# A change to a kernel

A Trainium2 kernel in raw Bass. Each change is traced through the code before it is run; then its result is given, and at the end why.

## The inputs

From the reference program:

~~~python
D_MODEL = 1024
BATCH = 1
SEQ = 1024
DEPTH = 2
QBLOCK = 128
WINDOW = 128
EPS = 1e-6
ROPE_THETA = 10000.0
MLA_HEADS = D_MODEL // 128
MLA_Q_RANK = D_MODEL // 4
MLA_KV_RANK = D_MODEL // 8
MLA_NOPE = 64
MLA_ROPE = 32
MLA_V = 64
SWA_HEADS = D_MODEL // 128
SWA_KV_HEADS = SWA_HEADS // 4
SWA_HEAD_DIM = 64
FOX_HEADS = D_MODEL // 64
FOX_HEAD_DIM = 64
FOX_WIDTH = FOX_HEADS * FOX_HEAD_DIM
FORGET_BIAS_INIT = 2.0
EVEN_WIDTH = MLA_HEADS * MLA_V + SWA_HEADS * SWA_HEAD_DIM
EVEN_SPLITS = (MLA_Q_RANK, MLA_KV_RANK, MLA_ROPE, SWA_HEADS * SWA_HEAD_DIM,
               SWA_KV_HEADS * SWA_HEAD_DIM, SWA_KV_HEADS * SWA_HEAD_DIM, EVEN_WIDTH)
ODD_SPLITS = (FOX_WIDTH, FOX_WIDTH, FOX_WIDTH, FOX_HEADS, FOX_WIDTH)
N_EVEN = (DEPTH + 1) // 2
N_ODD = DEPTH // 2
DEPTH_2 = 1
MIX_WIDTH = D_MODEL
MLSTM_WIDTH = D_MODEL // 2
MLSTM_HEADS = 4
MLSTM_HEAD_DIM = MLSTM_WIDTH // MLSTM_HEADS
CHUNK = 64
CONV_WIDTH = 4
POOL_WIDTH = MIX_WIDTH - MLSTM_WIDTH
MEM_LEN = 256
def setup_inputs(seed=0):
    out = dict(first_inputs(seed))
    for name, value in second_inputs(seed + 1).items():
        if name != "x":
            out[name + "_2"] = value
    return out
def setup_inputs(seed=0):
    import zlib
    import numpy as np
    out = dict(_drawn_inputs(seed))
    spreads = {}
    factors = {'e_g_in': 3.056,
     'e_g_q_a': 8.0,
     'e_g_kv_a': 8.0,
     'e_sinks': 36.514,
     'b_i_2': 64.0,
     'head_norm_g_2': 4.912,
     'router_bias_2': 2.912,
     'ln_moe_b_2': 2.853,
     'o_g_in': 8.0,
     'o_b_f': 5.364,
     'pool_scale_2': 3.677}
    for name, (base, spread) in spreads.items():
        noise = np.random.default_rng([zlib.crc32(name.encode()), seed]).standard_normal(out[name].shape)
        drawn = base * np.exp(spread * noise) if base else spread * noise
        out[name] = __import__('jax').numpy.asarray(drawn.astype(out[name].dtype))
    for name, factor in factors.items():
        out[name] = (out[name] * factor).astype(out[name].dtype)
    return out
~~~

## The kernel

This version passes the check below. Parts that the changes do not touch are left out, as marked.

~~~python
from contextlib import ExitStack
import concourse.bass as bass
from concourse import mybir
F32 = mybir.dt.float32
BF16 = mybir.dt.bfloat16
I32 = mybir.dt.int32
U32 = mybir.dt.uint32
ALU = mybir.AluOpType
ACT = mybir.ActivationFunctionType
AXX = mybir.AxisListType.X
MUL, ADD, SUB, MAX, MIN = ALU.mult, ALU.add, ALU.subtract, ALU.max, ALU.min
S = 1024
D = 1024
# ... lines 14 to 42 left out
KW = 256
class Event:
    def __init__(self, sem, base=0):
        self.sem, self.base, self.n = sem, base, 0
# ... lines 47 to 60 left out
    def wait_ge(self, event, value):
        if value > self.seen.get(id(event), 0):
            self.eng.wait_ge(event.sem, event.base + value)
            self.seen[id(event)] = value
class Chain:
    def __init__(self, eng, sem):
        self.eng, self.sem, self.n = eng, sem, 0
# ... lines 68 to 72 left out
def program(nc, x, positions, e_g_in, e_w_in, e_g_q_a, e_w_q_up, e_g_kv_a, e_w_kv_up, e_sinks, e_w_out,
# ... lines 74 to 78 left out
    with ctx:
# ... lines 80 to 86 left out
        identn = ctx.enter_context(nc.sbuf_tensor("identn", [128, 128], BF16))
# ... lines 88 to 103 left out
        HT = area(32 * KW).rearrange("p (k s) -> p k s", k=8)
        OT = area(32 * KW).rearrange("p (k s) -> p k s", k=8)
        WR = [area(16 * KW) for _ in range(4)]
        X0 = top[0]
        XB = [area(4 * KW) for _ in range(3)]
# ... lines 109 to 115 left out
        def bank(b, n=1):
            return PS[:, 512 * b:512 * (b + n)]
        def cols(buf, t):
            return buf[:, :, 128 * t:128 * t + 128]
        def tiled(buf, k):
            return buf.rearrange("p (k c) -> p k c", k=k)
# ... lines 122 to 127 left out
        def mm(o, a, b, start, stop):
            return pe.matmul(o, a, b, start=start, stop=stop)
# ... lines 130 to 141 left out
        wqk, wkv = tiled(w1[:, 0:1536], 2), w1[:, 1536:2560]
        w_g1 = tiled(weights("gates of mla", 2, 1), 8)
# ... lines 144 to 148 left out
        fw = [tiled(weights(f"fox {p}", (1, 3)[p % 2], 4), 8) for p in range(8)]
# ... lines 150 to 161 left out
        V = Waits(vec)
        C = Waits(act)
        P = Waits(pe)
        G = Waits(pool)
        Y = Waits(sync)
# ... lines 167 to 200 left out
        CQT, CKVT, KPT = OT[:, 6:8, :], w1[:, 3072:4096], OT[0:32, 4, :]
        snk = stats(8)
        ent = [stats(4) for _ in range(3)]
        an2 = [stats(8) for _ in range(3)]
# ... lines 205 to 216 left out
        def sp_entry():
# ... lines 218 to 230 left out
            for a in range(2):
                sync.dma_start(wkv[:, 512 * a:512 * a + 512].rearrange("p (h c) -> p h c", h=8),
                               up[a]).then_inc(d_w[1].sem, 16)
            load_k(w_g1, wi[:, 1184:1696], d_w[2])
# ... lines 235 to 291 left out
        def pe_entry():
            P.wait_ge(d_c, 16)
            P.wait_ge(const_done, 3)
            for i in range(NT + 2):
# ... lines 296 to 300 left out
                if 1 <= i <= NT:
# ... lines 302 to 307 left out
                    for k in range(NK):
                        m = mm(bank(6 + t % 2)[:, 0:416], HT[:, k, 128 * t:128 * t + 128], wA[:, k, :], k == 0, k == 7)
# ... lines 310 to 323 left out
        def act_entry():
# ... lines 325 to 327 left out
            for i in range(NT + 2):
# ... lines 329 to 336 left out
                if i < NT:
                    C.wait_ge(x_turned, 2 * i + 1)
                    act.activation(HT[:, 0:4, 128 * i:128 * i + 128], tiled(bank(4), 4), ACT.Copy).then_inc(ht_a.sem, 1)
# ... lines 340 to 347 left out
        def dve_entry():
# ... lines 349 to 353 left out
            for i in range(NT + 3):
# ... lines 355 to 363 left out
                if i < NT:
                    V.wait_ge(x_turned, 2 * i + 2)
                    vec.tensor_copy(HT[:, 4:8, 128 * i:128 * i + 128], tiled(bank(5), 4)).then_inc(ht_v.sem, 1)
                if i >= 3:
# ... lines 368 to 371 left out
                    vec.tensor_copy(CKVT[:, 128 * t:128 * t + 128], tb[:, 256:384])
# ... lines 373 to 389 left out
                    s = ent[(i + 1) % 3]
                    G.wait_ge(eps_done, i + 2)
                    root(s[:, 2:3], s[:, 1:2]).then_inc(pow_done.sem, 1)
                if i >= 2:
                    s = an2[(i - 2) % 3]
                    G.wait_ge(lat_eps, i - 1)
                    root(s[:, 4:6], s[:, 2:4]).then_inc(lat_root.sem, 1)
        QT8 = tiled(scr(0, 8192), 8)
        KA = [scr(32 + 4 * i, 1024) for i in range(4)]
        QTOK = [scr(48, 1024), scr(52, 1024)]
        q_proj, v_out, q_roped = event("q_projected"), event("q_and_v_out"), event("q_roped")
        q_turned, qt_a, qt_v = event("q_turned"), event("q_turned_by_act"), event("q_turned_by_dve")
        kpe_done = event("k_rope_copied")
        for e in (q_proj, v_out, q_roped, qt_a, qt_v):
            e.block(NT)
        q_turned.block(2 * NT)
        kpe_done.block(4)
        queries_over = over(v_out, qt_a, qt_v, kpe_done, q_turned)
        def pe_queries():
            meet(P, entry_over)
            landed(P, "up")
            for i in range(NT + 1):
                if i < NT:
                    P.wait_ge(v_out, i - 1)
                    sb, gb = bank(2 * (i % 2), 2), bank(6 + i % 2)
                    for n in range(2):
                        for k in range(2):
                            mm(sb[:, 512 * n:512 * n + 384], CQT[:, k, 128 * i:128 * i + 128],
                               wqk[:, k, 384 * n:384 * n + 384], k == 0, k == 1)
# ... lines 419 to 426 stand in the diff
                    P.wait_ge(qt_a, t)
                    P.wait_ge(qt_v, t)
                    for half in range(2):
                        tb = bank(4 + half)
                        for j in range(4):
                            h = 4 * half + j
                            m = tr(tb[0:96, 128 * j:128 * j + 128], QTOK[t % 2][:, 96 * h:96 * h + 96])
                        m.then_inc(q_turned.sem, 1)
        def act_queries():
            meet(C, entry_over)
            for i in range(NT + 1):
                if i < NT:
                    C.wait_ge(q_proj, i + 1)
                    C.wait_ge(q_turned, 2 * i - 2)
                    sb, gb, qt = bank(2 * (i % 2), 2), bank(6 + i % 2), QTOK[i % 2]
                    for n in range(2):
                        act.activation(qt[:, 384 * n:384 * n + 384], sb[:, 512 * n:512 * n + 384], ACT.Copy, scale=MSC)
                    act.activation(VM[:, i, :], gb, ACT.Copy, scale=0.5).then_inc(v_out.sem, 1)
                if i >= 1:
                    t = i - 1
                    C.wait_ge(q_turned, 2 * t + 1)
                    act.activation(QT8[0:96, 0:4, 128 * t:128 * t + 128], tiled(bank(4)[0:96, :], 4),
                                   ACT.Copy).then_inc(qt_a.sem, 1)
        def dve_queries():
            meet(V, entry_over)
            for i in range(NT + 1):
                if i < NT:
                    V.wait_ge(v_out, i + 1)
                    q3 = tiled(QTOK[i % 2][:, 0:768], 8)[:, :, 64:96]
# ... lines 456 to 472 left out
        at8 = [stats(8) for _ in range(6)]
        s_done, mx_done, ex_done = event("scores"), event("row_max"), event("exponentials")
        p_turned, pt_a, pt_v = event("weights_turned"), event("turned_weights_by_act"), event("turned_weights_by_dve")
        pv_done, gr_done, og_done = event("weighted_values"), event("gates_by_sums"), event("gated")
        f_pe, f_a, gate_done = event("filler_projected"), event("filler_out"), event("gate_ready")
        class Pairs:
            def __init__(self, pairs, units, gates, weights, turned_weights, gates_by_sums, gates_turned):
# ... lines 480 to 483 left out
                self.pv, self.og, self.gr = pv_done.block(2 * pairs), og_done.block(2 * pairs), gr_done.block(self.n)
# ... lines 485 to 494 left out
                self.f, self.fa = f_pe.block(units * pairs), f_a.block(units * pairs)
                self.g = gate_done.block(gates * pairs)
# ... lines 497 to 522 left out
        def turned_out(st, eng, i, h):
            t, m = i % 8, i % 4
            for c in range(1 + t // 4):
                key = ("p", i, h, c)
                if st.by_act(key) == (eng is C):
# ... lines 528 to 531 left out
        def pe_pairs(st, scores, values, filler):
            for s in range(st.n + 2):
                if s < st.n:
                    scores(s)
                if s >= 2 and (s - 2) % 4 == 3:
                    g = (s - 2) // 4
                    p, last = g // 2, 4 * (g % 2) + 3
                    P.wait_ge(og_done, st.og + g)
# ... lines 540 to 560 left out
        def act_pairs(st, exponentials, filler):
            for s in range(st.n + 1):
                if s < st.n:
                    exponentials(s)
                if s >= 1:
                    for dst, src in turned_out(st, C, s - 1, 0):
                        act.activation(dst, src, ACT.Copy).then_inc(pt_a.sem, 1)
                filler(s)
                if s >= 1:
                    for dst, src in turned_out(st, C, s - 1, 1):
                        act.activation(dst, src, ACT.Copy).then_inc(pt_a.sem, 1)
                    if s % 4 == 0 and st.by_act(("o", s // 4 - 1)):
                        st.turned(C, ("o", s // 4 - 1))
                        C.wait_ge(og_done, st.og + s // 4 - 1)
                        act.activation(st.GRT, bank(5), ACT.Copy).then_inc(pt_a.sem, 1)
        def dve_pairs(st, largest, gate, gate_ready, filler):
            for s in range(st.n + 2):
                if s < st.n:
                    largest(s)
                if 1 <= s <= st.n:
# ... lines 581 to 584 left out
                    V.wait_ge(gate_done, gate_ready(p, t))
                    if i >= 4:
                        st.turned(V, ("o", i // 4 - 1))
                    vs.done()
                    vec.tensor_tensor(tiled(st.GR[:, i % 4, :], 2), tiled(gate(p, t), 2),
                                      a8[:, 4:6].rearrange("p (h c) -> p h c", c=1).to_broadcast([128, 2, 64]),
                                      MUL).then_inc(gr_done.sem, 1)
                if s >= 2 and (s - 2) % 4 == 3:
                    g = (s - 2) // 4
                    V.wait_ge(pv_done, st.pv + g + 1)
                    st.emptied(V, ("o", g))
                    vec.tensor_tensor(OT[:, g // 2, 512 * (g % 2):512 * (g % 2) + 512], bank(6), st.GRT, MUL).then_inc(og_done.sem, 1)
                if 1 <= s <= st.n:
                    for h in range(2):
                        for dst, src in turned_out(st, V, s - 1, h):
                            vec.tensor_copy(dst, src).then_inc(pt_v.sem, 1)
                    if s % 4 == 0 and not st.by_act(("o", s // 4 - 1)):
                        st.turned(V, ("o", s // 4 - 1))
                        V.wait_ge(og_done, st.og + s // 4 - 1)
                        vec.tensor_copy(st.GRT, bank(4)).then_inc(pt_v.sem, 1)
                filler(s)
        OG = [stats(128) for _ in range(2)]
        GE = [XB[2][:, 0:256], XB[2][:, 256:512]]
        def act_gate(src, u, free):
            C.wait_ge(gate_done, free)
            act.activation(GE[u % 2][:, 0:128], src, ACT.Tanh, scale=0.5).then_inc(f_a.sem, 1)
        def dve_gate(dst, src, u, f):
            V.wait_ge(f_a, f)
            vec.scalar_tensor_tensor(dst, GE[u % 2][:, 0:128], 1.0, src, ADD, MUL).then_inc(gate_done.sem, 1)
        GT = [tiled(XB[0], 8), tiled(XB[1], 8)]
        PM = [scr(48, 1024), scr(52, 1024), scr(56, 1024)]
# ... lines 616 to 660 stand in the diff
                    m = act.activation(KA[2 * (q % 2) + h][0:64, 512 * n:512 * n + 512], zb[64 * h:64 * h + 64, :], ACT.Copy)
                m.then_inc(f_a.sem, 1)
# ... lines 663 to 683 stand in the diff
                for b in range(0, n, 512):
                    w = min(512, n - b)
                    mm(sc[:, b:b + w], QT8[0:96, 2 * p + h, 128 * t:128 * t + 128], KA[2 * (p % 2) + h][0:96, b:b + w], True,
# ... lines 687 to 697 stand in the diff
            for h in range(2):
                C.wait_ge(mx_done, mla.mx + 2 * s + h + 1)
                if 2 * s + h >= 3:
                    i, h_ = divmod(2 * s + h - 3, 2)
                    mla.turned(C, ("p", i, h_, i % 8 // 4))
                act.activation(mla.weights(s, h)[:, 0:n], bank(2 * h, 2)[:, 0:n], ACT.Exp, bias=a8[:, h:h + 1],
# ... lines 704 to 711 stand in the diff
            for h in range(2):
                V.wait_ge(s_done, mla.s + 2 * s + h + 1)
# ... lines 714 to 721 stand in the diff
        QS = [scr(12, 1024), scr(16, 1024)]
        SW = [scr(20 + 2 * i, 512) for i in range(4)]
        PW = [scr(28 + 2 * i, 512) for i in range(4)]
        DM = CST[:, C_DM:C_DM + 256]
        sw_added, sw_max, sw_exp = event("window_masked"), event("window_max"), event("window_exponentials")
        sw_turned, sw_out, sw_pv, sw_gated = event("window_turned"), event("window_turned_out"), event("window_values"), event("window_gated")
        ws_done = event("window_scores")
        for e in (sw_added, sw_max, sw_exp, sw_pv, sw_gated, ws_done):
            e.block(32)
        sw_turned.block(64)
        sw_out.block(64)
        swa_f, swa_fa, swa_g = f_pe.block(50), f_a.block(50), gate_done.block(32)
        swa_over = over(sw_gated, sw_out, f_a, gate_done, sw_turned, sw_pv)
        def pe_swa_filler(u, b, free):
            P.wait_ge(f_a, swa_fa + free)
            q, j = (u - 10) // 10, u % 10
            if free > 10:
                P.wait_ge(gate_done, swa_g + 8 * ((free - 10) // 10) + max((free - 10) % 10 - 2, 0))
            if u < 2:
                for k in range(NK):
                    m = mm(bank(b), w_skv[:, k, 0:128], HT[:, k, 512 * u:512 * u + 512], k == 0, k == 7)
            elif u < 10:
                t = u - 2
                for k in range(NK):
                    m = mm(bank(b)[:, 0:128], HT[:, k, 128 * t:128 * t + 128], w_skv[:, k, 128:256], k == 0, k == 7)
            elif j < 2:
                landed(P, "queries of swa")
                for k in range(NK):
                    m = mm(bank(b), w_sq[:, k, 128 * q:128 * q + 128], HT[:, k, 512 * j:512 * j + 512], k == 0, k == 7)
            else:
                t = j - 2
                landed(P, "gates of swa")
                for k in range(NK):
                    m = mm(bank(b)[:, 0:128], HT[:, k, 128 * t:128 * t + 128], w_g2[:, k, 128 * q:128 * q + 128], k == 0, k == 7)
            m.then_inc(f_pe.sem, 1)
        def act_swa_filler(u, b):
            C.wait_ge(f_pe, swa_f + u + 1)
            q, j = (u - 10) // 10, u % 10
            if u < 2:
# ... lines 761 to 764 left out
                m.then_inc(f_a.sem, 1)
            elif u < 10:
                act.activation(VS[:, u - 2, :], bank(b)[:, 0:128], ACT.Copy, scale=0.5).then_inc(f_a.sem, 1)
            elif j < 2:
                C.wait_ge(ws_done, 8 * (q - 1))
                act.activation(QS[q % 2][:, 512 * j:512 * j + 512], bank(b), ACT.Copy, scale=0.125).then_inc(f_a.sem, 1)
# ... lines 771 to 773 left out
        def dve_swa_filler(u, b):
            q, j = (u - 10) // 10, u % 10
            if u >= 10 and j >= 2:
                V.wait_ge(sw_gated, 8 * (q - 1))
                dve_gate(GT[q % 2][:, j - 2, :], bank(b)[:, 0:128], 8 * q + j - 2, swa_fa + u + 1)
# ... lines 779 to 789 left out
        def pe_swa():
# ... lines 791 to 794 left out
            for s in range(32 + 3):
                if s < 32:
# ... lines 797 to 801 left out
                    P.wait_ge(f_a, swa_fa + 10 + 10 * p + 2)
# ... lines 803 to 818 left out
                if 2 <= s <= 33:
# ... lines 820 to 824 left out
                    P.wait_ge(gate_done, swa_g + 8)
# ... lines 826 to 869 left out
        def dve_swa():
# ... lines 871 to 873 left out
            for s in range(32 + 2):
# ... lines 875 to 900 left out
                if s >= 2:
# ... lines 902 to 905 left out
                    V.wait_ge(gate_done, swa_g + 8 * p + t + 1)
# ... lines 907 to 909 left out
                    for h in range(2):
                        m = vec.scalar_tensor_tensor(OG[i % 2][:, 64 * h:64 * h + 64], bank(6)[:, 64 * h:64 * h + 64],
                                                     a8[:, 6 + h:7 + h], GT[p % 2][:, t, 64 * h:64 * h + 64], MUL, MUL)
# ... lines 913 to 915 left out
        def sp_window():
            wi = e_w_in[0]
            Y.wait_ge(f_pe, swa_f)
            load_k(w_skv, wi[:, 928:1184], d_w[1])
            load_k(w_g2, wi[:, 1696:2208], d_w[2])
            Y.wait_ge(pv_done, mla.pv + 8)
            load_k(w_sq, wi[:, 416:928], d_w[0])
            load_k(w_o1[0], e_w_out[0][:, 0:512], d_w[3])
            Y.wait_ge(f_pe, swa_f + 50)
# ... lines 925 to 939 left out
        def pe_out(st, w, names, before, more=None, ahead=None):
# ... lines 941 to 943 left out
            for i in range(NT + 2):
# ... lines 945 to 951 left out
                elif i == NT and ahead is not None:
# ... lines 953 to 958 left out
                if i >= 2 and more is not None:
# ... lines 960 to 962 left out
        def act_turned(st, t):
            C.wait_ge(x_turned, st.turn + 2 * t + 1)
            act.activation(HT[:, 0:4, 128 * t:128 * t + 128], tiled(bank(4), 4), ACT.Copy).then_inc(ht_a.sem, 1)
        def dve_turned(st, t):
            V.wait_ge(x_turned, st.turn + 2 * t + 2)
            vec.tensor_copy(HT[:, 4:8, 128 * t:128 * t + 128], tiled(bank(5), 4)).then_inc(ht_v.sem, 1)
        def act_out_rms(st, before, stored):
            meet(C, before)
            for i in range(NT + 1):
                if i < NT:
                    C.wait_ge(res_done, st.res + i + 1)
                    C.wait_ge(x_turned, st.turn + 2 * i - 2)
                    if stored is not None and i >= 2:
# ... lines 976 to 1027 left out
        PF = [scr(48, 1024), scr(52, 1024), XB[0], XB[1]]
        LC, NLC = XB[0], XB[1]
        bfc = stats(1)
        d_wf, d_bf = event("forget_weights_landed"), event("forget_bias_landed")
        wf_zero = event("gate_weights_zeroed")
        d_aug = [event(f"decay_rows_landed_{i}") for i in range(4)]
        ff_proj, ff_biased, ff_exp, decay_done = event("forget_projected"), event("forget_biased"), event("forget_exp"), event("decay_summed")
        for d in d_aug[0:2]:
            d.block(32 * 4)
        d_decays = d_aug[2]
        d_decays.block(16)
        d_aug[3].block(0)
        fox = Pairs(8, 8, 4, lambda i, h: PF[2 * (i % 2) + h], [tiled(WR[0], 8), tiled(WR[2], 8)], tiled(scr(56, 512), 4), scr(58, 512))
        fox_over = over(og_done, pt_a, pt_v, f_a, gate_done, p_turned, pv_done)
        def load_fox(p):
            wo_ = o_w_in[0]
            for j, at in enumerate((0, 1024, 2048, 3088)):
                load_k(fw[p][:, :, 128 * j:128 * j + 128], wo_[:, at + 128 * p:at + 128 * p + 128], d_w[(1, 3)[p % 2]])
        def load_decays(p):
            for h in range(2):
                load(NB[p % 2][:, h, :], row(decays[2 * p + h]), d_aug[p % 2])
        def sp_fox_first():
            load(WF[:, :, 0:16], o_w_in[0][:, 3072:3088].rearrange("(k p) c -> p k c", p=128), d_wf)
            load(bfc[0:16, :], o_b_f[0].rearrange("(p a) -> p a", a=1), d_bf)
            load_fox(0)
        def sp_fox():
            Y.wait_ge(proj_done, out1.proj + NT)
            load_fox(1)
            Y.wait_ge(decay_done, 2)
            sync.dma_start(decays, LC[0:16, :]).then_inc(d_decays.sem, 16)
            Y.wait_ge(d_decays, 16)
# ... lines 1059 to 1065 stand in the diff
                    Y.wait_ge(mx_done, fox.mx + 16 * p)
                    load_decays(p + 1)
# ... lines 1068 to 1076 stand in the diff
            m.then_inc(ff_proj.sem, 1)
        def pe_fox_ahead():
            P.wait_ge(ht_a, out1.a + 4)
# ... lines 1080 to 1090 stand in the diff
                for half in range(2):
                    t = 2 * (j - 4) + half
                    for k in range(NK):
# ... lines 1094 to 1105 stand in the diff
            else:
                t, z3 = 2 * (j - 4), tiled(zb, 2)
                C.wait_ge(pv_done, fox.pv + 2 * (q - 1))
# ... lines 1109 to 1125 stand in the diff
                for h in range(2):
                    mm(bank(2 * h, 2)[:, b:b + w], QF[p % 2][64 * h:64 * h + 64, 128 * t:128 * t + 128],
                       KF[p % 2][64 * h:64 * h + 64, b:b + w], True, b + w != n)
# ... lines 1129 to 1151 stand in the diff
                C.wait_ge(mx_done, fox.mx + 2 * s + h + 1)
                w = fox.weights(s, h)[:, 0:n]
                act.activation(w, w, ACT.Exp, bias=a8[:, h:h + 1], scale=-1.0, accum_out=a8[:, 2 + h:3 + h]).then_inc(ex_done.sem, 1)
        def act_fox():
            meet(C, out1_over)
            C.wait_ge(ff_biased, 3)
# ... lines 1158 to 1168 stand in the diff
            for h in range(2):
                V.wait_ge(s_done, fox.s + 2 * s + h + 1)
                if s >= 2:
                    fox.turned(V, ("p", s - 2, h, (s - 2) % 8 // 4))
                vec.tensor_tensor_reduce(fox.weights(s, h)[:, 0:n], NB[p % 2][:, h, 0:n], bank(2 * h, 2)[:, 0:n], 1.0, BIG,
                                         ADD, MIN, a8[:, h:h + 1]).then_inc(mx_done.sem, 1)
        def dve_fox():
            meet(V, out1_over)
            stored_all(V)
            V.wait_ge(d_bf, 16)
            for n in range(2):
                V.wait_ge(ff_proj, n + 1)
                vec.tensor_scalar(LC[0:16, 512 * n:512 * n + 512], bank(6 + n)[0:16, :], bfc[0:16, :], None,
                                  ADD).then_inc(ff_biased.sem, 1)
            V.wait_ge(ff_biased, 2)
            lf, e, zz = LC[0:16, :], NLC[0:16, :], XB[2][0:16, :]
            vec.scalar_tensor_tensor(e, lf, -1.0, lf, MUL, MAX).then_inc(ff_biased.sem, 1)
            vs(vec.memset(zz, 1.0))
            V.wait_ge(ff_exp, 1)
            vs(vec.scalar_tensor_tensor(lf, lf, 0.0, e, MIN, SUB))
# ... lines 1189 to 1199 stand in the diff
        s_out2 = [d.block(16 * 4) for d in d_sn]
        x2_stored = over(*d_sn)
        out2_over = over(res_done, xn_done, ht_a, ht_v, x_turned, proj_done)
        def sp_out2():
            meet(Y, fox_over)
            stored_all(Y)
            load(GN_O, row(g_final), d_g)
            for t in range(3):
                load_tile(x1, t, out2)
            sp_mixer_first()
            for t in range(NT):
                Y.wait_ge(xn_done, out2.xn + t + 1)
                sync.dma_start(x2[128 * t:128 * t + 128, :], XN[t % 2]).then_inc(d_sn[t % 2].sem, 16)
                if t + 3 < NT:
                    load_tile(x1, t + 3, out2)
        f_v = event("filler_out_by_dve")
        class Units:
            def __init__(self, order):
                self.order = order
                self.of = {}
                n = {"a": 0, "v": 0}
                for i, (key, eng) in enumerate(order):
                    self.of[key] = (i, eng, n[eng])
                    n[eng] += 1
                self.p, self.a, self.v = f_pe.block(len(order)), f_a.block(n["a"]), f_v.block(n["v"])
            def bank(self, key):
                return bank(6 + self.of[key][0] % 2)
            def free(self, key):
                i = self.of[key][0]
# ... lines 1229 to 1231 left out
            def emptied(self, eng, key):
                _, by, n = self.of[key]
                if by == "a":
                    eng.wait_ge(f_a, self.a + n + 1)
                else:
                    eng.wait_ge(f_v, self.v + n + 1)
            def made(self, eng, key):
                eng.wait_ge(f_pe, self.p + self.of[key][0] + 1)
        XW = A[:, X0:X0 + 12 * KW]
        CV = [(OT[:, 4, :], OT[:, 5, :]), (scr(4.5, 1024), scr(8.5, 1024))]
# ... lines 1242 to 1252 left out
        NUM = [XW[:, 2080 + 160 * i:2240 + 160 * i] for i in range(5)]
# ... lines 1254 to 1286 left out
        for s in sorted(POOLS):
            for piece in POOLS[s]:
                if piece[0] == "u":
                    order.append((piece, "a"))
# ... lines 1291 to 1295 left out
        mix_over = over(f_pe, f_a, f_v, hn_out, hn_turned, z_done, num_read, em_done)
# ... lines 1297 to 1328 left out
        def pe_mix_qk(h, w, n):
            landed(P, f"mix {h}")
            zb = mix.free(("qk"[w], h, n))
            for k in range(NK):
                m = mm(zb, mw[h][:, k, 128 * w:128 * w + 128], HT[:, k, 512 * n:512 * n + 512], k == 0, k == 7)
            m.then_inc(f_pe.sem, 1)
        def pe_mix_vo(h, t):
            zb = mix.free(("vo", h, t))
            for k in range(NK):
                m = mm(zb[:, 0:256], HT[:, k, 128 * t:128 * t + 128], mw[h][:, k, 256:512], k == 0, k == 7)
            m.then_inc(f_pe.sem, 1)
        def pe_mix_wb(h):
            P.wait_ge(gate_step, 7)
            for n in range(2):
                mm(mix.free(("wb", h, n)), SEL[0:4, 128 * h:128 * h + 128], T1[0:4, 512 * n:512 * n + 512], True,
                   True).then_inc(f_pe.sem, 1)
# ... lines 1345 to 1368 left out
        def act_mix_qk(h, w, n):
            zb = zb_of(h, w)
            C.wait_ge(conv_done, (w, 2 - 2 * w)[h] if h < 2 else 2 * h - 1 + w)
            mix.made(C, ("qk"[w], h, n))
            act.activation(zb[:, 3 + 512 * n:515 + 512 * n], mix.bank(("qk"[w], h, n)), ACT.Copy).then_inc(f_a.sem, 1)
        def act_mix_vo(h, t):
# ... lines 1375 to 1377 left out
            zb = mix.bank(("vo", h, t))
            act.activation(VO[h % 2][:, t, 0:128], zb[:, 0:128], ACT.Copy)
            act.activation(VO[h % 2][:, t, 130:258], zb[:, 128:256], ACT.Tanh, scale=0.5).then_inc(f_a.sem, 1)
# ... lines 1381 to 1390 left out
        def dve_conv(h, w, taps):
# ... lines 1392 to 1394 left out
            cv, ch, zb = CV[h % 2][w], 4 * w + h, zb_of(h, w)
            for j in taps:
                if j == 0:
                    vs(vec.tensor_scalar(cv, zb[:, 0:1024], CW[:, ch, 0:1], None, MUL))
                    continue
                vs.done()
                m = vec.scalar_tensor_tensor(cv, zb[:, j:j + 1024], CW[:, ch, j:j + 1], cv, MUL, ADD)
# ... lines 1402 to 1421 left out
        def dve_mix_prepare(h, j):
            if j == 2:
                dve_conv(h, 0, range(4))
            elif j == 4:
                dve_mix_silu(h, 0)
                dve_conv(h, 1, range(2))
            elif j == 5:
                dve_conv(h, 1, range(2, 4))
                dve_mix_wb(h)
            elif j == 6:
                dve_mix_silu(h, 1)
            elif j == 7:
                for half in range(2):
                    dve_mix_kt(h, half)
        def pe_mix_gates(n):
            gb = mix.free(("ig", n))
            for k in range(NK):
                m = mm(gb[0:36, :], WF[:, k, :], HT[:, k, 512 * n:512 * n + 512], k == 0, k == 7)
            m.then_inc(f_pe.sem, 1)
# ... lines 1441 to 1445 left out
        def pe_mix_gates_2():
# ... lines 1447 to 1452 left out
            mm(mix.free("so")[:, 0:32], ones_r[:, 0:128], SO4[0:4, :], True, True).then_inc(f_pe.sem, 1)
# ... lines 1454 to 1527 left out
        def pe_mixer():
# ... lines 1529 to 1542 left out
            for s in range(32 + 3):
# ... lines 1544 to 1550 left out
                if 1 <= s <= 32:
                    i = s - 1
                    h, t = i // 8, i % 8
                    zb = bank(2 + i % 2)
# ... lines 1555 to 1559 left out
                    mm(zb[:, 0:129], EM[i % 4], VO[h % 2][:, t, 0:129], True, True)
                    m = mm(zb[:, 129:258], KTM[h % 2][:, t, :], VO[h % 2][:, t, 0:129], True, True)
                    if t:
                        P.wait_ge(cs_done, i)
                        m = mm(zb[:, 258:387], CV[h % 2][0][:, 128 * t:128 * t + 128], CS[:, 0:129], True, True)
# ... lines 1565 to 1610 left out
        def dve_chunk(i):
            h, t = i // 8, i % 8
            zb, num, s = bank(2 + i % 2), NUM[i % 5][:, 0:132], NUM[i % 5][:, 136:152]
            V.wait_ge(z_done, i + 1)
            V.wait_ge(cs_done, i)
            if t == 0:
                vec.tensor_copy(CS[:, 0:129], zb[:, 129:258]).then_inc(cs_done.sem, 1)
                vec.tensor_copy(num[:, 0:129], zb[:, 0:129]).then_inc(num_read.sem, 1)
            else:
                vec.scalar_tensor_tensor(CS[:, 0:129], CS[:, 0:129], SOb[:, i:i + 1], zb[:, 129:258], MUL,
                                         ADD).then_inc(cs_done.sem, 1)
                vs(vec.tensor_scalar(num[:, 0:129], zb[:, 258:387], GC[:, t, 32 + h:33 + h], 0.25 * SCALE_M, MUL, MUL))
                vs.done()
                vec.tensor_tensor(num[:, 0:129], num[:, 0:129], zb[:, 0:129], ADD).then_inc(num_read.sem, 1)
# ... lines 1625 to 1687 left out
        def pe_pools(s):
            for piece in POOLS.get(s, ()):
                g = piece[1]
                if piece[0] == "u":
# ... lines 1692 to 1694 left out
                    for k in range(NK):
                        m = mm(ub, w_pin[:, k, 128 * g:128 * g + 128], HT[:, k, 512 * n:512 * n + 512], k == 0, k == 7)
                    m.then_inc(f_pe.sem, 1)
                else:
                    landed(P, "pool mix")
                    P.wait_ge(pool_in, 4 - g)
                    for n in range(2):
                        mm(mix.free(("pm", g, n)), w_pmix[:, g, :], UM[g % 2][:, 512 * n:512 * n + 512], True,
                           True).then_inc(f_pe.sem, 1)
        def act_pools(s):
            for piece in POOLS.get(s, ()):
                if piece[0] == "u":
# ... lines 1707 to 1712 left out
                    act.activation(UP[1 - g % 2][:, 512 * n:512 * n + 512], mix.bank(piece), ACT.Copy).then_inc(f_a.sem, 1)
                else:
                    g = piece[1]
                    C.wait_ge(z_done, 24)
                    for n in range(2):
                        mix.made(C, ("pm", g, n))
                        act.activation(OT[:, 4 + g, 512 * n:512 * n + 512], mix.bank(("pm", g, n)), ACT.Identity,
                                       scale=PSC[:, g:g + 1]).then_inc(f_a.sem, 1)
# ... lines 1721 to 1741 left out
        lnst = [stats(18) for _ in range(3)]
# ... lines 1743 to 1750 left out
        def dve_out_ln(st, before, xb, gains, stored, per=16):
# ... lines 1752 to 1774 left out
        def act_out_ln(st, before, ahead=None):
            meet(C, before)
            for t in range(NT):
                if t == NT - 1 and ahead is not None:
# ... lines 1779 to 1817 left out
        ent8 = [stats(12) for _ in range(3)]
# ... lines 1819 to 1847 left out
        def pe_cross_keys(j, c):
# ... lines 1849 to 1852 left out
            m.then_inc(f_pe.sem, 1)
# ... lines 1854 to 1863 left out
        def pe_cross():
# ... lines 1865 to 1869 left out
            for j in range(2):
                landed(P, f"memory {2 + j}")
                for t in range(2):
# ... lines 1873 to 1875 left out
                    m.then_inc(f_pe.sem, 1)
            for j in range(2):
                landed(P, f"cross {j}")
                for c in range(4):
                    for n in range(2):
                        qb = xu.free(("q", j, c, n))
                        for k in range(NK):
                            m = mm(qb, wq[j][:, k, 128 * c:128 * c + 128], HT[:, k, 512 * n:512 * n + 512], k == 0, k == 7)
                        m.then_inc(f_pe.sem, 1)
# ... lines 1885 to 1929 left out
        def act_cross():
            meet(C, out3_over)
            for j in range(2):
                for c in range(4):
                    xu.made(C, ("k", j, c))
                    act.activation(KX[:, 4 * j + c, :], xu.bank(("k", j, c))[:, 0:256], ACT.Copy).then_inc(f_a.sem, 1)
            for j in range(2):
                for c in range(4):
                    for n in range(2):
                        xu.made(C, ("q", j, c, n))
                        act.activation(OT[:, 4 * j + c, 512 * n:512 * n + 512], xu.bank(("q", j, c, n)), ACT.Copy,
                                       scale=1.0 / 16.0).then_inc(f_a.sem, 1)
# ... lines 1942 to 2034 left out
        def pe_route(t):
            P.wait_ge(d_r, 48)
            for k in range(NK):
                m = mm(bank(6)[:, 16 * t:16 * t + 16], HT[:, k, 128 * t:128 * t + 128], RW[:, k, :], k == 0, k == 7)
# ... lines 2039 to 2045 left out
        M1, N1, M2, N2, TT = [rt(32) for _ in range(5)]
# ... lines 2047 to 2052 left out
        SIDE, KIND = rt(16), rt(32)
# ... lines 2054 to 2078 left out
        def dve_route():
# ... lines 2080 to 2134 left out
            kind = KIND.rearrange("p (a s c b) -> p a s c b", a=2, s=2, b=2)
            vs(vec.tensor_scalar(kind[:, :, 1, :, 0], kind[:, :, 1, :, 0], 128.0, None, ADD))
            vs(vec.tensor_scalar(kind[:, :, :, :, 1], kind[:, :, :, :, 1], 256.0, None, ADD))
# ... lines 2138 to 2398 left out
        HS = [scr(40 + 2 * i, 512) for i in range(2)]
# ... lines 2400 to 2415 left out
        def pe_all():
            for e in range(16):
                wb, wd = tiled(WR[e % 2], 8), tiled(WD[e % 2], 2)
                P.wait_ge(fb_w[e % 2], 48 * (e // 2 + 1))
                for t in range(NT):
# ... lines 2421 to 2425 left out
                    for k in range(NK):
                        m = mm(bank(6 + i % 2), HT[:, k, 128 * t:128 * t + 128], wb[:, k, :], k == 0, k == 7)
# ... lines 2428 to 2449 left out
        def dve_all():
            V.wait_ge(d_put, 384)
            V.wait_ge(fb_x4, 16)
            for i in range(128):
                e, t = i // 8, i % 8
                hs, zb = HS[i % 2], bank(6 + i % 2)
# ... lines 2456 to 2460 left out
                vf(vec.scalar_tensor_tensor(hs[:, 0:256], hs[:, 256:512], gw3[:, t, e:e + 1], zb[:, 0:256], MUL, MUL))
                vf.done()
                vec.tensor_tensor(hs[:, 0:256], hs[:, 0:256], zb[:, 256:512], MUL).then_inc(fb_h.sem, 1)
# ... lines 2464 to 2620 left out
def kernel(**inputs):
# ... lines 2622 to 2627 left out
    for name in _INS:
        a = _np.ascontiguousarray(inputs[name])
        arrays[f"in_{name}_dram"] = a
        args.append(nc.dram_tensor(f"in_{name}_dram", a.shape, _mybir.dt.from_np(a.dtype), kind="ExternalInput").ap())
    a = constants()
    arrays["in_tables_dram"] = a
    args.append(nc.dram_tensor("in_tables_dram", a.shape, _mybir.dt.from_np(a.dtype), kind="ExternalInput").ap())
    args.append(nc.dram_tensor("out_0_dram", (1, S, D), F32, kind="ExternalOutput").ap())
# ... lines 2636 to 2638 left out
~~~

## The check

Each version is built for the chip and then run in the instruction-level simulator with its race detector on. The run must end, and the outputs must be finite and agree with the reference within bounds. A version can fail by a data race, a semaphore race, a deadlock, NaN or inf, wrong values, a read of memory that it has not written, or a refusal by the build. The simulator fills memory that was never written with NaN and refuses most reads of bytes that still belong to an earlier tile.

## Change 1, to the kernel above

~~~diff
--- before.py
+++ after.py
@@ -419,8 +419,8 @@
                     mm(gb, CKVT[:, 128 * i:128 * i + 128], wkv[:, 512:1024], True, True).then_inc(q_proj.sem, 1)
                 if i == NT:
                     P.wait_ge(v_out, NT)
-                    for j in range(4):
-                        pe_mla_first(j)
+                    for u in range(4):
+                        pe_mla_unit(u)
                 if i >= 1:
                     t = i - 1
                     P.wait_ge(q_roped, t + 1)
@@ -616,45 +616,47 @@
         mla = Pairs(4, 10, 8, lambda i, h: PM[(2 * i + h) % 3], [tiled(WR[0], 8), tiled(A[:, 12288:16384], 8)],
                     tiled(XB[2][:, 512:1024], 4), w1[:, 2560:3072])
         mla_over = over(og_done, pt_a, pt_v, f_a, gate_done, p_turned, pv_done)
+        MLA_FIRST = [("g", 0, 0), ("g", 0, 1), ("k", 0, 0), ("g", 0, 2)]
+        MLA_STEPS = [[] for _ in range(32)]
+        for q in range(4):
+            MLA_STEPS[8 * q].append(("k", q, 1))
+            if q < 3:
+                MLA_STEPS[8 * q + 6].append(("k", q + 1, 0))
+            for t in range(8):
+                if q or t > 2:
+                    MLA_STEPS[8 * q + t].append(("g", q, t))
+        MLA_UNITS = MLA_FIRST + [u for step in MLA_STEPS for u in step]
         MLA_BANKS = (6, 7, 0, 1)
-        MLA_UNITS = [("g", 0), ("g", 1), ("k", 0), ("g", 2), ("k", 1)] + [("g", t) for t in range(3, 8)]
-        MLA_STEPS = ((0,), (1,), (2, 3), (4, 5), (6,), (7,), (8,), (9,))
-        def mla_bank(q, u):
-            if q == 0:
-                return bank(MLA_BANKS[u % 4])
+        def mla_bank(u):
+            if u < 4:
+                return bank(MLA_BANKS[u])
             return bank(6 if MLA_UNITS[u][0] == "k" else 7)
         def mla_gates(u):
-            return len([x for x in MLA_UNITS[:max(u, 0)] if x[0] == "g"])
-        def pe_mla_unit(q, u):
-            kind, n = MLA_UNITS[u]
+            return len([x for x in MLA_UNITS[:u] if x[0] == "g"])
+        def mla_steps(s):
+            return [MLA_UNITS.index(x) for x in MLA_STEPS[s]] if s < 32 else []
+        def pe_mla_unit(u):
+            kind, q, n = MLA_UNITS[u]
             if kind == "k":
-                m = mm(mla_bank(q, u), wkv[:, 128 * q:128 * q + 128], CKVT[:, 512 * n:512 * n + 512], True, True)
+                m = mm(mla_bank(u), wkv[:, 128 * q:128 * q + 128], CKVT[:, 512 * n:512 * n + 512], True, True)
             else:
                 landed(P, "gates of mla")
                 for k in range(NK):
-                    m = mm(mla_bank(q, u)[:, 0:128], HT[:, k, 128 * n:128 * n + 128], w_g1[:, k, 128 * q:128 * q + 128],
+                    m = mm(mla_bank(u)[:, 0:128], HT[:, k, 128 * n:128 * n + 128], w_g1[:, k, 128 * q:128 * q + 128],
                            k == 0, k == 7)
             m.then_inc(f_pe.sem, 1)
-        def pe_mla_first(u):
-            P.wait_ge(f_a, mla.fa + u - 3)
-            P.wait_ge(gate_done, mla.g + mla_gates(u - 3))
-            pe_mla_unit(0, u)
         def pe_mla_filler(s):
-            q = s // 8 + 1
-            if q > 3:
-                return
-            for u in MLA_STEPS[s % 8]:
-                if MLA_UNITS[u][0] == "k":
-                    P.wait_ge(f_a, mla.fa + 10 * q + u)
-                    P.wait_ge(og_done, mla.og + 2 * (q - 1))
-                else:
-                    P.wait_ge(f_a, mla.fa + 10 * q + (u - 1 if u in (3, 5) else u))
-                    P.wait_ge(gate_done, mla.g + 8 * q + mla_gates(u))
-                pe_mla_unit(q, u)
-        def act_mla_unit(q, u):
-            C.wait_ge(f_pe, mla.f + 10 * q + u + 1)
-            zb = mla_bank(q, u)
-            kind, n = MLA_UNITS[u]
+            for u in mla_steps(s):
+                kind, q, n = MLA_UNITS[u]
+                P.wait_ge(f_a, mla.fa + u)
+                P.wait_ge(gate_done, mla.g + mla_gates(u))
+                if kind == "k":
+                    P.wait_ge(og_done, mla.og + s // 4 - (s % 4 < 2))
+                pe_mla_unit(u)
+        def act_mla_unit(u):
+            C.wait_ge(f_pe, mla.f + u + 1)
+            zb = mla_bank(u)
+            kind, q, n = MLA_UNITS[u]
             if kind == "k":
                 C.wait_ge(s_done, mla.s + 16 * (q - 1))
                 for h in range(2):
@@ -663,21 +665,19 @@
             else:
                 act_gate(zb[:, 0:128], 8 * q + n, mla.g + 8 * q + n - 1)
         def act_mla_filler(s):
-            if s < 24:
-                for u in MLA_STEPS[s % 8]:
-                    act_mla_unit(s // 8 + 1, u)
-        def dve_mla_unit(q, u):
-            kind, n = MLA_UNITS[u]
+            for u in mla_steps(s):
+                act_mla_unit(u)
+        def dve_mla_unit(u):
+            kind, q, n = MLA_UNITS[u]
             if kind == "g":
-                dve_gate(GT[q % 2][:, n, :], mla_bank(q, u)[:, 0:128], 8 * q + n, mla.fa + 10 * q + u + 1)
+                dve_gate(GT[q % 2][:, n, :], mla_bank(u)[:, 0:128], 8 * q + n, mla.fa + u + 1)
         def dve_mla_filler(s):
-            if s < 24:
-                for u in MLA_STEPS[s % 8]:
-                    dve_mla_unit(s // 8 + 1, u)
+            for u in mla_steps(s):
+                dve_mla_unit(u)
         def pe_mla_scores(s):
             p, t = s // 8, s % 8
             n = 128 * (t + 1)
-            P.wait_ge(f_a, mla.fa + 10 * p + 5)
+            P.wait_ge(f_a, mla.fa + MLA_UNITS.index(("k", p, t // 4)) + 1)
             for h in range(2):
                 P.wait_ge(ex_done, mla.ex + 2 * s - 1 + h)
                 sc = bank(2 * h, 2)
@@ -687,11 +687,9 @@
                        b + w != n)
                 mm(sc[:, n - 128:n], identb[:, :], maskq[:, :], False, True).then_inc(s_done.sem, 1)
         def pe_mla():
-            for u in range(4, 10):
-                pe_mla_first(u)
             meet(P, queries_over)
-            P.wait_ge(f_a, mla.fa + 9)
-            P.wait_ge(gate_done, mla.g + 7)
+            P.wait_ge(f_a, mla.fa + 4)
+            P.wait_ge(gate_done, mla.g + 3)
             pe_pairs(mla, pe_mla_scores, lambda p, h, b: VM[:, b, 64 * (2 * p + h):64 * (2 * p + h) + 64], pe_mla_filler)
         def act_mla_exponentials(s):
             n, a8 = 128 * (s % 8 + 1), at8[s % 6]
@@ -704,8 +702,8 @@
                                accum_out=a8[:, 2 + h:3 + h]).then_inc(ex_done.sem, 1)
         def act_mla():
             meet(C, queries_over)
-            for u in range(10):
-                act_mla_unit(0, u)
+            for u in range(4):
+                act_mla_unit(u)
             act_pairs(mla, act_mla_exponentials, act_mla_filler)
         def dve_mla_largest(s):
             n, a8 = 128 * (s % 8 + 1), at8[s % 6]
@@ -714,8 +712,8 @@
                 vec.tensor_reduce(a8[:, h:h + 1], bank(2 * h, 2)[:, 0:n], AXX, MAX, negate=True).then_inc(mx_done.sem, 1)
         def dve_mla():
             meet(V, queries_over)
-            for u in range(10):
-                dve_mla_unit(0, u)
+            for u in range(4):
+                dve_mla_unit(u)
             dve_pairs(mla, dve_mla_largest, lambda p, t: GT[p % 2][:, t, :], lambda p, t: mla.g + 8 * p + t + 1, dve_mla_filler)
         KS = [scr(0, 1024), scr(4, 1024)]
         VS = tiled(scr(8, 1024), 8)
@@ -1059,7 +1057,7 @@
             load_decays(0)
             load_decays(1)
             for p in range(8):
-                Y.wait_ge(f_pe, fox.f + 8 * (p + 1))
+                Y.wait_ge(f_pe, fox.f + FOX_UNITS.index((p, 7)) + 1)
                 if p + 2 < 8:
                     load_fox(p + 2)
                 if 1 <= p < 7:
@@ -1068,9 +1066,20 @@
                 if p == 6:
                     load_k(w_o2[1], o_w_out[0][:, 512:1024], d_w[1])
             load_k(w_o2[0], o_w_out[0][:, 0:512], d_w[3])
+        FOX_UNITS = [(0, j) for j in range(4)]
+        for s in range(64):
+            if s % 2 == 0:
+                FOX_UNITS.append((s // 8, 4 + s % 8 // 2))
+            elif s < 56:
+                FOX_UNITS.append((s // 8 + 1, s % 8 // 2))
         FOX_BANKS = (0, 1, 6, 7)
-        def fox_bank(q, j):
-            return bank(7) if q else bank(FOX_BANKS[j % 4])
+        def fox_step(s):
+            u = s + 4 if s < 56 else 60 + (s - 56) // 2 if s < 64 and s % 2 == 0 else None
+            return u
+        def fox_bank(u):
+            return bank(7) if u >= 4 else bank(FOX_BANKS[u])
+        def fox_gates(u):
+            return len([x for x in FOX_UNITS[:u] if x[1] >= 4])
         def pe_forget(n):
             for k in range(NK):
                 m = mm(bank(6 + n)[0:16, :], WF[:, k, 0:16], HT[:, k, 512 * n:512 * n + 512], k == 0, k == 7)
@@ -1080,11 +1089,12 @@
             P.wait_ge(ht_v, out1.v + 4)
             P.wait_ge(d_wf, 16)
             pe_forget(0)
-        def pe_fox_unit(q, j):
+        def pe_fox_unit(u):
+            q, j = FOX_UNITS[u]
             landed(P, f"fox {q}")
-            zb = fox_bank(q, j)
+            zb = fox_bank(u)
             if j < 4:
-                w, n = j // 2, j % 2
+                w, n = j % 2, j // 2
                 for k in range(NK):
                     m = mm(zb, fw[q][:, k, 128 * w:128 * w + 128], HT[:, k, 512 * n:512 * n + 512], k == 0, k == 7)
             else:
@@ -1094,12 +1104,12 @@
                         m = mm(zb[:, 256 * half:256 * half + 256], HT[:, k, 128 * t:128 * t + 128], fw[q][:, k, 256:512],
                                k == 0, k == 7)
             m.then_inc(f_pe.sem, 1)
-        def act_fox_unit(q, j):
-            u = 8 * q + j
+        def act_fox_unit(u):
+            q, j = FOX_UNITS[u]
             C.wait_ge(f_pe, fox.f + u + 1)
-            zb = fox_bank(q, j)
+            zb = fox_bank(u)
             if j < 4:
-                w, n = j // 2, j % 2
+                w, n = j % 2, j // 2
                 C.wait_ge(s_done, fox.s + 16 * (q - 1))
                 act.activation((QF, KF)[w][q % 2][:, 512 * n:512 * n + 512], zb, ACT.Copy,
                                scale=(-0.125, 1.0)[w]).then_inc(f_a.sem, 1)
@@ -1109,17 +1119,18 @@
                 act.activation(VG[q % 2][:, t:t + 2, 0:128], z3[:, :, 0:128], ACT.Copy, scale=0.5)
                 C.wait_ge(gate_done, fox.g + 4 * q + j - 5)
                 act.activation(tiled(GE[j % 2], 2), z3[:, :, 128:256], ACT.Tanh, scale=0.5).then_inc(f_a.sem, 1)
-        def dve_fox_unit(q, j):
+        def dve_fox_unit(u):
+            q, j = FOX_UNITS[u]
             if j >= 4:
                 t = 2 * (j - 4)
-                V.wait_ge(f_a, fox.fa + 8 * q + j + 1)
+                V.wait_ge(f_a, fox.fa + u + 1)
                 V.wait_ge(p_turned, fox.t + 26 * (q - 1))
                 vec.scalar_tensor_tensor(VG[q % 2][:, t:t + 2, 128:256], tiled(GE[j % 2], 2), 1.0,
-                                         tiled(fox_bank(q, j), 2)[:, :, 128:256], ADD, MUL).then_inc(gate_done.sem, 1)
+                                         tiled(fox_bank(u), 2)[:, :, 128:256], ADD, MUL).then_inc(gate_done.sem, 1)
         def pe_fox_scores(s):
             p, t = s // 8, s % 8
             n = 128 * (t + 1)
-            P.wait_ge(f_a, fox.fa + 8 * p + 4)
+            P.wait_ge(f_a, fox.fa + FOX_UNITS.index((p, 1 + 2 * (t // 4))) + 1)
             P.wait_ge(mx_done, fox.mx + 2 * s)
             for b in range(0, n, 512):
                 w = min(512, n - b)
@@ -1129,23 +1140,27 @@
             for h in range(2):
                 mm(bank(2 * h, 2)[:, n - 128:n], identn[:, :], maskq[:, :], False, True).then_inc(s_done.sem, 1)
         def pe_fox_filler(s):
-            if s < 56:
-                q, j = s // 8 + 1, s % 8
-                P.wait_ge(f_a, fox.fa + s + 8)
-                P.wait_ge(gate_done, fox.g + 4 * q + max(j - 4, 0))
-                pe_fox_unit(q, j)
+            u = fox_step(s)
+            if u is not None:
+                P.wait_ge(f_a, fox.fa + u)
+                P.wait_ge(gate_done, fox.g + fox_gates(u))
+                pe_fox_unit(u)
         def pe_fox():
             meet(P, out1_over)
             pe_forget(1)
-            for j in range(8):
-                if j >= 2:
-                    P.wait_ge(ff_biased, min(j - 1, 2))
-                P.wait_ge(f_a, fox.fa + j - 3)
-                P.wait_ge(gate_done, fox.g + j - 7)
-                pe_fox_unit(0, j)
-            P.wait_ge(f_a, fox.fa + 8)
-            P.wait_ge(gate_done, fox.g + 3)
+            for u in range(4):
+                if u >= 2:
+                    P.wait_ge(ff_biased, u - 1)
+                pe_fox_unit(u)
             pe_pairs(fox, pe_fox_scores, lambda p, h, b: VG[p % 2][:, b, 64 * h:64 * h + 64], pe_fox_filler)
+        def act_fox_filler(s):
+            u = fox_step(s)
+            if u is not None:
+                act_fox_unit(u)
+        def dve_fox_filler(s):
+            u = fox_step(s)
+            if u is not None:
+                dve_fox_unit(u)
         def act_fox_exponentials(s):
             n, a8 = 128 * (s % 8 + 1), at8[s % 6]
             for h in range(2):
@@ -1158,11 +1173,10 @@
             cs(act.activation(NLC[0:16, :], NLC[0:16, :], ACT.Exp, scale=-1.0))
             cs.done()
             act.activation(NLC[0:16, :], NLC[0:16, :], ACT.Ln, bias=1.0).then_inc(ff_exp.sem, 1)
-            for j in range(8):
-                if j == 4:
-                    C.wait_ge(decay_done, 2)
-                act_fox_unit(0, j)
-            act_pairs(fox, act_fox_exponentials, lambda s: act_fox_unit(s // 8 + 1, s % 8) if s < 56 else None)
+            for u in range(4):
+                act_fox_unit(u)
+            C.wait_ge(decay_done, 2)
+            act_pairs(fox, act_fox_exponentials, act_fox_filler)
         def dve_fox_largest(s):
             p, n, a8 = s // 8, 128 * (s % 8 + 1), at8[s % 6]
             V.wait_ge(d_aug[p % 2], 32 * (p // 2 + 1))
@@ -1189,11 +1203,9 @@
             vs.done()
             vec.tensor_tensor_scan(lf, zz, lf, 0.0, MUL, ADD).then_inc(decay_done.sem, 1)
             vec.tensor_scalar(identn[:, :], identb[:, :], -1.0, None, MUL).then_inc(decay_done.sem, 1)
-            for j in range(8):
-                dve_fox_unit(0, j)
             vec.memset(WF[:, :, :], 0.0).then_inc(wf_zero.sem, 1)
             dve_pairs(fox, dve_fox_largest, lambda p, t: VG[p % 2][:, t, 128:256], lambda p, t: fox.g + 4 * p + t // 2 + 1,
-                      lambda s: dve_fox_unit(s // 8 + 1, s % 8) if s < 56 else None)
+                      dve_fox_filler)
         out2 = Step(True)
         g_out2 = d_g.block(16)
         x_out2 = x_block()
~~~

### Trace

1. Hunks in order.
- `pe_queries`: first four MLA units called through `pe_mla_unit(u)`.
- MLA block: `MLA_FIRST`, `MLA_STEPS`, flat `MLA_UNITS`; k units on bank 6, gates on bank 7; waits on `f_a`, `gate_done`, `og_done` renumbered.
- ACT and DVE MLA fillers: indexed by u. `pe_mla_scores`: waits for its own k half. `pe_mla`, `act_mla`, `dve_mla`: prologue cut from ten units to four.
- `sp_fox`: weight reload waits for unit (p, 7).
- `FOX_UNITS`, `fox_step`, `fox_bank`, `fox_gates`; Q/K units take w = j % 2, n = j // 2.
- Fox scores, filler and prologue: the `f_a` 8 and `gate_done` 3 waits removed from `pe_fox`; ACT's `decay_done` wait placed after four units; DVE's eight prologue units removed.

2. Unit count for MLA. 4 first, 4 of ("k", q, 1), 3 of ("k", q+1, 0), and 32 - 3 = 29 gates give 40, equal to `units * pairs` = 10 * 4. So `swa_f` still follows the last MLA unit, and `Y.wait_ge(f_pe, swa_f)` keeps the reload of the weights behind it.

3. First four units: banks 6, 7, 0, 1. `P.wait_ge(v_out, NT)` precedes them, so ACT has read every sb and gb. Before the scores, `P.wait_ge(f_a, mla.fa + 4)` and `gate_done` 3 cover the three gates and one k. Closed.

4. Bank 6, k against weighted values. The group work of `pe_pairs` falls at s = 4g + 5. At s = 6, k(1,0) waits og 6//4 - 0 = 1: group 0, from s = 5, has been read. At s = 8, k(1,1) waits 2 - 1 = 1; group 1 comes at s = 9. At s = 24 the wait is 6 - 1 = 5, groups 0 to 4. In the other direction, the gate after k in the same step waits `f_a` ≥ u, which includes k, before s = 9. For q = 0, k(0,1) at s = 0 is covered by the gate at s = 3, before s = 5.

5. Can that same-step wait hang? PE in filler(8) waits for ACT's filler(8), which follows exponentials(8); its h = 1 part needs the turn of (7, 0). Whether PE turns head 0 before its filler lies in left-out lines 540 to 560. ACT's own order, head 0 then filler, would fit, but this stays undecided and gets no weight as a finding.

6. MLA operands. Scores at s = 8 need k(1,0) from s = 6; at s = 12, k(1,1) from s = 8; the index waits name these. KA is overwritten only after `s_done` 16(q-1), which ends pair q-2. Gates: step 8q + t produces g(q, t), and `gate_ready` is 8p + t + 1 one step later on DVE. No gap.

7. Fox count: 4 + 56 + 4 = 64 = 8 * 8. `fox_step(0)` = 4, `fox_step(55)` = 59, `fox_step(56)` = 60, `fox_step(62)` = 63, and odd steps from 57 on give None. Scores at t < 4 wait for j = 1 (Q and K of n = 0), at t ≥ 4 for j = 3. Right columns.

8. Fox prologue banks 0, 1, 6, 7: `ff_biased` ≥ 1 before bank 6 and ≥ 2 before bank 7 cover the forget projections. Scores(0) wait `f_a` 2, so banks 0 and 1 are emptied; filler(0) waits `f_a` 4, so banks 6 and 7 are too.

9. VG before the weighted values. Group 2p at s = 8p + 5 needs t 0 to 3, made at 8p and 8p + 2; filler 8p + 3 waits for them. Unit 63, at s = 62, has no later filler wait, but the values at s = 65 need the exponentials of s = 63, which ACT issues after filler(62) on its strict FIFO queue. Closed through that chain, provided the turns wait on `ex_done`.

10. ACT's scratch. GE is `XB[2][:, 0:256]`, and `zz` is rows 0 to 15 of `XB[2]`, read by the scan. `C.wait_ge(decay_done, 2)` now stands between the four Q/K units and the pairs, ahead of the first Tanh. The scratch is safe.

11. Removed PE waits, listed: `f_a` 8 and `gate_done` fox.g + 3 before the pairs, plus the per-unit `f_a` and `gate_done`. What did gate 3 order besides banks? In the old `dve_fox` the gate units were issued after `vec.tensor_scalar(identn[:, :], identb[:, :], -1.0, ...)`, and the third gate came well after it, with ACT's own `decay_done` 2 wait before unit 4 as another link. `identn` is the stationary operand of `mm(bank(2 * h, 2)[:, n - 128:n], identn[:, :], maskq[:, :], False, True)` in `pe_fox_scores`.

12. Is there another edge from the `identn` write to PE at s = 0? PE's waits in order:
- `meet(P, out1_over)`, before this phase's write.
- `ff_biased` 1 and 2: DVE raises both before the absolute value, the scan and `identn`.
- `f_a` ≥ fox.fa + 2: ACT's units 0 and 1, which follow its Ln. ACT's `decay_done` wait comes only after unit 3.
- `mx_done` ≥ fox.mx + 0: met by earlier blocks.

None depends on `decay_done` 2. The whole of `pe_fox_scores` and `pe_fox` is visible, and neither waits on `decay_done`. `pe_pairs` calls `scores(s)` first in step 0, and filler(0), whose `f_a` 4 wait would not help either, comes later.

13. Timing at that point. After Ln raises `ff_exp`, ACT only has to copy units 0 and 1 (512 columns each) to release PE. DVE meanwhile runs a 1024-column scalar_tensor_tensor, a 1024-column scan and then `identn`. By the clock PE can reach the mask matmul first and read old or unwritten bytes; if PE's own four units take longer it may come after. Either way nothing orders the write against the read. The Trainium skill says the engines are independent and that unsynchronised access to one memory is a hazard.

14. Remaining places. `load_fox(p + 2)` waits for (p, 7), the last reader of fw[p], at 8p + 6, while (p+2, 0) is needed at 8(p+1) + 1. `WF` is zeroed after `ff_proj` 2. LC is overwritten as PF[2] only at s = 1, behind the decay rows' landing, which follows the LC store. These close.

15. Weighing. The MLA half holds, apart from the unseen PE order of step 5. The fault that shows in printed lines is the lost edge from DVE's `identn` to PE's first fox scores. A race detector should report it; an unwritten read of `identn` or wrong values are possible only if the timing falls that way. The forecast is a data race on `identn`.

Verdict before the run: it fails with a data race (chance of passing: 10 in 100).

### Result

The version failed with a data race.

~~~text
RaceCondition: Single-core race (core 0)
READ(identn) without proper synchronization with prior op WRITE(identn) which is DVE instruction #782, but this READ is only synchronized with DVE instructions through #778.
Prior Instruction I-12909 : DVE TensorScalarPtr out=[dt.bfloat16@identn_set:[[128, 128], [1, 128]]] in=[dt.bfloat16@identb_set:[[128, 128], [1, 128]], -1] op0=AluOpType.mult reverse0=False op1=AluOpType.bypass reverse1=False apply_transpose=False is_tensor_scalar_addr=False is_scalar_tensor_tensor=False is_tensor_tensor_scan=False negate_second_output=False  update:S[decay_summed]++1
Current Instruction I-3145 :  PE Matmult out=[dt.float32@banks_set:[[4096, 128], [1, 128]]] in=[dt.bfloat16@maskq_set:[[128, 128], [1, 128]], dt.bfloat16@identn_set:[[128, 128], [1, 128]]] start_tensor_calc=False stop_tensor_calc=True tile_size=(128, 128) tile_position=(0, 0)  update:S[scores]++1
~~~

## Trying a fix

Steps 11 and 12 found this. DVE #782, which writes `identn` and raises `decay_summed`, is the second `decay_done` increment; PE's mask matmul I-3145 in `pe_fox_scores` is ordered only through DVE #778. A wait on `decay_done` 2 before `pe_pairs` supplies the edge.

~~~diff
--- before.py
+++ after.py
@@ -1153,4 +1153,5 @@
                     P.wait_ge(ff_biased, u - 1)
                 pe_fox_unit(u)
+            P.wait_ge(decay_done, 2)
             pe_pairs(fox, pe_fox_scores, lambda p, h, b: VG[p % 2][:, b, 64 * h:64 * h + 64], pe_fox_filler)
         def act_fox_filler(s):
~~~

Every read of `identn` by PE now follows the write that raises `decay_done` to 2. That write needs only `ff_proj` 2, the bias load and ACT's Ln, all independent of the fox scores, so the wait closes no cycle. No increment or count changes. The remaining risk is a later fox race that the stop at the first scores hid, likely in the final gate units, though the printed waits cover them. Chance of passing: 86 in 100.

The patched version passed the check.

The run confirms that the added wait closes the race, and the check found no second failure; the patched version was not run on a chip. It cures the fault. It gives up the overlap of the step 0 score products with the `identn` write; a wait just before the mask matmul in `pe_fox_scores` would keep it. "needs only `ff_proj` 2, the bias load and ACT's Ln" is false: `meet(V, out1_over)` and `stored_all(V)` also precede the write.

## Why change 1 failed

A constant built on one engine needs a wait chain to its first reader on another. The code gives PE one before the change: it waited for `fox.fa + 8` and `fox.g + 3` ahead of the pairs. ACT's unit 4 stood behind `C.wait_ge(decay_done, 2)`, and DVE issued its gate units after `identn`.

A chip is exposed too: the Trainium skill says engines run independently and unsynchronised access to one memory is a real hazard. Whether PE would in fact arrive first was not run.

The trace in hindsight. The forecast was right. Steps 11 and 12 decided it, and they hold.

Four details are false, none affecting the verdict. Step 1, "k units on bank 6, gates on bank 7": that holds only from unit 4 on, since the first four take banks 6, 7, 0 and 1, as step 3 says. Step 6, "step 8q + t produces g(q, t)": for q = 0, t = 0 to 2 come from `MLA_FIRST`. Step 9, "filler 8p + 3 waits for them": at p = 7 `fox_step(59)` is None, and filler 60 (unit 62) waits instead. Step 10, "GE is `XB[2][:, 0:256]`": that is `GE[0]`; `GE[1]` is columns 256 to 512. Step 12's list of PE's waits also leaves out `landed(P, f"fox {q}")` in `pe_fox_unit`; for q = 0 it waits for the weights of `load_fox(0)`, which `sp_fox_first` issues without a wait on `decay_done`, so the step's conclusion stands.

Step 5 rested on left-out lines; the run of the patched version shows no hang there in the simulator. Step 13's timing was a guess. The trace named no second fault, and the patched version passed without another repair.

To carry over. When a change shortens a prologue and drops waits, list every read or write that the dropped waits ordered before a conflicting access on another engine, including the writes of constants such as `identn`, and find a remaining wait chain that still orders each such pair.
